# A change to a kernel

A Trainium2 kernel in Tile. Each change is traced through the code before it is run; then its result is given, and at the end why.

## The inputs

From the reference program:

~~~python
D_MODEL = 1024
BATCH = 1
SEQ = 256
DEPTH = 1
GRID_W = 64
CTX_LEN = 256
MLA_HEADS = 8
MLA_Q_RANK = 256
MLA_KV_RANK = 256
MLA_NOPE = 64
MLA_ROPE = 32
MLA_V = 64
MLA_SCALE = (MLA_NOPE + MLA_ROPE) ** -0.5
Q_BLOCK = 128
RET_HEADS = 4
RET_DK = 128
RET_DV = 128
RET_CHUNK = 128
D_FF = 2816
CONV_WIDTH = 3
ROPE_BASE = 10000.0
EPS = 1e-6
MLA_WIDTH = MLA_HEADS * MLA_V
RET_WIDTH = RET_HEADS * RET_DV
MIX_WIDTH = MLA_WIDTH + RET_WIDTH
IN_SIZES = (MLA_Q_RANK, MLA_KV_RANK, MLA_ROPE, RET_HEADS * RET_DK, RET_HEADS * RET_DK, RET_WIDTH, RET_WIDTH)
IN_SPLITS = tuple(int(v) for v in np.cumsum(IN_SIZES)[:-1])
IN_COLS = int(sum(IN_SIZES))
CHUNK = 64
D_MIX = D_MODEL
SWA_HEAD_DIM = 64
SWA_HEADS = (D_MIX // 2) // SWA_HEAD_DIM
SWA_KV_HEADS = 2
SWA_WIDTH = SWA_HEADS * SWA_HEAD_DIM
SWA_KV_WIDTH = SWA_KV_HEADS * SWA_HEAD_DIM
WINDOW = 128
WINDOW_CHUNKS = WINDOW // CHUNK
HGRN_HEAD_DIM = 128
HGRN_WIDTH = D_MIX - SWA_WIDTH
D_IN = sum(IN_SIZES_2)
MEM_LEN = 256
def setup_inputs(seed=0):
    out = dict(first_inputs(seed))
    for name, value in second_inputs(seed + 1).items():
        if name != "x":
            out[name + "_2"] = value
    return out
def setup_inputs(seed=0):
    import zlib
    import numpy as np
    out = dict(_drawn_inputs(seed))
    spreads = {}
    factors = {'g_norm1': 7.161,
     'g_q': 8.0,
     'g_kv': 8.0,
     'g_ret': 8.0,
     'g_norm2': 6.408,
     'conv_b': 6.005,
     'sinks_2': 64.0,
     'hgrn_lb_2': 5.966}
    for name, (base, spread) in spreads.items():
        noise = np.random.default_rng([zlib.crc32(name.encode()), seed]).standard_normal(out[name].shape)
        drawn = base * np.exp(spread * noise) if base else spread * noise
        out[name] = __import__('jax').numpy.asarray(drawn.astype(out[name].dtype))
    for name, factor in factors.items():
        out[name] = (out[name] * factor).astype(out[name].dtype)
    return out
~~~

## The kernel

This version passes the check below. Parts that the changes do not touch are left out, as marked.

~~~python
import math
from contextlib import ExitStack, nullcontext
import numpy as np
import concourse.bass as bass
import concourse.tile as tile
from concourse import mybir
F32 = mybir.dt.float32
F32R = mybir.dt.float32r
BF16 = mybir.dt.bfloat16
U32 = mybir.dt.uint32
AF = mybir.ActivationFunctionType
ALU = mybir.AluOpType
AX = mybir.AxisListType
PSUM = bass.MemoryType.PSUM
P = 128
T = 256
D = 1024
KD = D // P
FF = 2816
KF = FF // P
EPS = 1e-6
LAG = 6
GPS = [(g, k) for g in (2, 4, 3, 5) for k in range(8)]
PR = {}
FM_COLS = {}
_o = 0
for _n, _w in (("c", 8), ("c_ctx", 8), ("g_norm1", 8), ("g_norm2", 8), ("g_q", 2), ("g_kv", 2),
               ("conv0", 44), ("conv1", 44), ("conv2", 44), ("conv_b", 44), ("g_mem", 8),
               ("g_mix_pre", 8), ("g_x_pre", 8), ("g_ffn_pre", 8), ("lb0", 4), ("lb1", 4), ("b_sc1", 8)):
    FM_COLS[_n] = (_o, _o + _w)
    _o += _w
NFM = _o
ROW_COLS = {}
_o = 0
for _n, _w in (("g_ret", 512), ("onorm", 128), ("sinks", 8), ("ret_decay", 8), ("g_final", 1024),
               ("g_mix_post", 1024), ("g_x_post", 1024), ("g_ffn_post", 1024), ("b_ada", 6144)):
    ROW_COLS[_n] = (_o, _o + _w)
    _o += _w
NROW = _o
CST = {}
_o = 0
for _n, _w in (("ident", 128), ("mcos", 64), ("msin", 64), ("rcos", 128), ("rsin", 256), ("wexp", 4),
               ("rpos", 384), ("rneg", 384), ("ipos", 256)):
    CST[_n] = (_o, _o + _w)
# ... lines 45 to 53 left out
def body(tc, A, out):
    nc = tc.nc
    es = ExitStack()
    with es:
        _body(nc, tc, A, out, es)
def _body(nc, tc, A, out, es):
    pool = lambda name, bufs=1, **kw: es.enter_context(tc.tile_pool(name=name, bufs=bufs, **kw))
    hp = lambda n: tc.high_priority(offset=PR[n]) if PR.get(n) else nullcontext()
    def prio(n):
        def wrap(f):
            def g(*a, **k):
                with hp(n):
                    return f(*a, **k)
            return g
        return wrap
    cp = pool("cp")
    ps = pool("ps", space=PSUM)
    sm = pool("sm", bufs=3)
    per = pool("per")
    def acc_tile():
        return ps.tile([P, 512], F32, tag="acc", name="acc", bufs=4)
    def tr_tile():
        return ps.tile([P, 512], F32, tag="tr", name="tr", bufs=2)
    def at_tile():
        return ps.tile([P, 512], F32, tag="at", name="at", bufs=2)
    def small(w=1, tag="sm", bufs=None):
        kw = {} if bufs is None else {"bufs": bufs}
        return sm.tile([P, w], F32, tag=f"{tag}{w}", name=f"{tag}{w}", **kw)
    fm = cp.tile([P, NFM], F32, name="fm")
    nc.sync.dma_start(fm, A["fm"])
    FM = lambda n, i=None: (fm[:, FM_COLS[n][0]:FM_COLS[n][1]] if i is None
                            else fm[:, FM_COLS[n][0] + i:FM_COLS[n][0] + i + 1])
    def bc_row(dst, name, a=0, b=None):
        o, e = ROW_COLS[name]
        e = e if b is None else o + b
        o = o + a
        nc.sync.dma_start(dst, A["rows"][0:1, o:e].broadcast_to([P, e - o]))
    mhalf = cp.tile([P, 8], F32, name="mhalf")
    nc.vector.memset(mhalf, -0.5)
    ones = cp.tile([P, P], F32, name="ones")
    nc.vector.memset(ones, 1.0)
    ident = cp.tile([P, P], F32, name="ident")
    nc.sync.dma_start(ident, A["cst1"][:, 0:128])
    junk = cp.tile([P, 512], BF16, name="junk")
    def finish_rstd(ss, n, w=1, mul=None):
        r = small(w, "rs")
        nc.gpsimd.tensor_scalar(out=r, in0=ss, scalar1=1.0 / n, scalar2=EPS, op0=ALU.mult, op1=ALU.add)
        nc.gpsimd.tensor_tensor(out=r, in0=r, in1=mhalf[:, 0:w], op=ALU.pow)
        return r
    def rms(parts, n):
        parts = [p[:, i:min(i + 512, p.shape[-1])] for p in parts for i in range(0, p.shape[-1], 512)]
        ss = small(len(parts), "ss")
        for i, a in enumerate(parts):
            w = a.shape[-1]
            nc.scalar.activation(junk[:, 0:w], a, AF.Square, accum_out=ss[:, i:i + 1])
        if len(parts) > 1:
            s1 = small(1, "ss")
            nc.vector.tensor_tensor(out=s1, in0=ss[:, 0:1], in1=ss[:, 1:2], op=ALU.add)
            ss = s1
        return finish_rstd(ss, n)
    def split_from(h, l, src):
        nc.scalar.copy(h, src)
        nc.vector.tensor_tensor(out=l, in0=src, in1=h.bitcast(F32), op=ALU.subtract)
    def transpose_split(src, dh, dl, nblk):
        for b in range(0, nblk, 4):
            m = min(4, nblk - b)
            t = tr_tile()
            for j in range(m):
                nc.tensor.transpose(t[:, j * P:(j + 1) * P], src[:, (b + j) * P:(b + j + 1) * P], ident)
            tv = t[:, 0:m * P].rearrange("p (j n) -> p j n", j=m)
            split_from(dh[:, b:b + m, :], dl[:, b:b + m, :], tv)
    class Xt:
        def __init__(self, pl, tag, nk, n, bufs):
            self.h = pl.tile([P, nk, n], F32R, tag=tag + "h", name=tag + "h", bufs=bufs)
            self.l = pl.tile([P, nk, n], F32R, tag=tag + "l", name=tag + "l", bufs=bufs)
        def half(self, t):
            return self.h[:, :, t * P:(t + 1) * P], self.l[:, :, t * P:(t + 1) * P]
    def mm3(accs, xh, xl, wh, wl, first, last):
        for i, a in enumerate(accs):
            nc.tensor.matmul(a, lhsT=xh, rhs=wh[i], start=first, stop=False)
        for i, a in enumerate(accs):
            nc.tensor.matmul(a, lhsT=xh, rhs=wl[i], start=False, stop=False)
        for i, a in enumerate(accs):
            nc.tensor.matmul(a, lhsT=xl, rhs=wh[i], start=False, stop=last)
    class Weights:
        def __init__(self, pl, nraw, nsplit):
            self.base, self.nraw, self.nsplit = pl, nraw, nsplit
            self.ext, self.next, self.n = None, 0, 0
        def extend(self, pl, nsplit):
            self.ext, self.next, self.n = pl, nsplit, 0
        def raw(self):
            return self.base.tile([P, 1024], F32, tag="raw", name="raw", bufs=self.nraw)
        def pair(self):
            n = self.n
            self.n += 1
            late = self.ext is not None and (n // self.next) % 2
            pl, tag, bufs = (self.ext, "x", self.next) if late else (self.base, "w", self.nsplit)
            return [pl.tile([P, 1024], F32R, tag=tag + c, name=tag + c, bufs=bufs) for c in "hl"]
        def unit(self, ap, nk, width, gains=None):
            n = nk * width
            raw = self.raw()
# ... lines 155 to 172 left out
    class Unit:
        def __init__(self, W, ap, ks, width, gain=None):
            self.W, self.ap, self.ks, self.width, self.gain = W, ap, ks, width, gain
            self.t = None
        def get(self):
            if self.t is None:
                g = None if self.gain is None else [FM(self.gain, k) for k in self.ks]
                self.t = self.W().unit(self.ap, len(self.ks), self.width, g)
            return self.t
    def units_for(W, w, c0, width, K, gain=None):
        nk = max(1, min(K, 1024 // width))
        res = []
        for k in range(0, K, nk):
            res.append(Unit(W, w[k * P:(k + nk) * P, c0:c0 + width], list(range(k, k + nk)), width, gain))
        return res
    def gemm_unit(accs, xs, u, K):
        wh, wl = u.get()
        for j, k in enumerate(u.ks):
            o = j * u.width
            step = u.width if u.width <= 512 else 512
            whs = [wh[:, o + i:o + i + step] for i in range(0, u.width, step)]
            wls = [wl[:, o + i:o + i + step] for i in range(0, u.width, step)]
            mm3(accs, xs[0][:, k, :], xs[1][:, k, :], whs, wls, k == 0, k == K - 1)
    xr = [per.tile([P, D], F32, name=f"xr{t}") for t in range(2)]
    KV = lambda shape, dt=F32: per.tile(list(shape), dt, tag="kv", name="kv", bufs=4)
    kTm = [KV((P, 4, T)) for _ in range(2)]
    vm = [KV((P, D)) for _ in range(2)]
    A2 = per.tile([P, 8], F32, name="A2")
    B2 = per.tile([P, 8], F32, name="B2")
    XT = lambda: Xt(per, "xT", 8, T, 2)
    bct = lambda: per.tile([P, D], F32, tag="bc", name="bc", bufs=2)
    WP = Weights(pool("wp"), 5, 4)
    W = lambda: WP
    silc = cp.tile([P, 8, 2], F32, name="silc")
    nc.scalar.activation(silc.rearrange("p k s -> p s k"), fm[:, 0:16].rearrange("p (s k) -> p s k", s=2), AF.Silu)
    with ExitStack() as e1:
        p1 = lambda name, bufs=1: e1.enter_context(tc.tile_pool(name=name, bufs=bufs))
        s = p1("s1")
        S8 = lambda shape=(P, 8, T), dt=F32: s.tile(list(shape), dt, tag="s8", name="s8", bufs=4)
        S4 = lambda shape=(P, 1024), dt=F32: s.tile(list(shape), dt, tag="s4", name="s4", bufs=9)
        S2 = lambda shape=(P, 512), dt=F32: s.tile(list(shape), dt, tag="s2", name="s2", bufs=5)
        S1 = lambda shape=(P, 256), dt=F32: s.tile(list(shape), dt, tag="s1k", name="s1k", bufs=3)
        c1 = s.tile([P, NC1 - 128], F32, name="c1")
        C1 = lambda n: c1[:, CST[n][0] - 128:CST[n][1] - 128]
        memr = []
        for t in range(2):
            m = S4()
            nc.sync.dma_start(m, A["mem"][t * P:(t + 1) * P, :])
            memr.append(m)
        memT_h = S8(dt=F32R)
        memT_l = S8(dt=F32R)
        for t in range(2):
            r = rms([memr[t]], D)
            mn = S4()
            nc.scalar.activation(mn, memr[t], AF.Copy, scale=r)
            transpose_split(mn, memT_h[:, :, t * P:(t + 1) * P], memT_l[:, :, t * P:(t + 1) * P], 8)
        def ada_acc(g, eng=None):
            a = S4()
            nc.gpsimd.memset(a, 0.0)
            o = ROW_COLS["b_ada"][0] + g * 1024
            nc.sync.dma_start(a[0:1, :], A["rows"][0:1, o:o + 1024])
            return a
        def ada_unit(g, k, accs):
            raw = W().raw()
            nc.sync.dma_start(raw, A["w_ada"][k * P:(k + 1) * P, g * 1024:(g + 1) * 1024])
            if (g, k) in GPS:
                a, off = accs[0]
                nc.scalar.activation(raw, raw, AF.Copy, scale=silc[:, k, off:off + 1])
                nc.gpsimd.tensor_tensor(out=a, in0=a, in1=raw, op=ALU.add)
                return
            for a, off in accs:
                nc.vector.scalar_tensor_tensor(out=a, in0=raw, scalar=silc[:, k, off:off + 1], in1=a,
                                               op0=ALU.mult, op1=ALU.add)
        def ada_fm(acc, dst):
            for b in range(0, 8, 4):
                t = tr_tile()
                for j in range(4):
                    nc.tensor.matmul(t[:, j:j + 1], lhsT=acc[:, (b + j) * P:(b + j + 1) * P], rhs=ones[:, 0:1],
                                     start=True, stop=True)
                nc.vector.tensor_copy(dst[:, b:b + 4], t[:, 0:4])
        def ada_bc(acc, dst):
            for i in range(2):
                t = tr_tile()
                nc.tensor.matmul(t, lhsT=ones, rhs=acc[:, i * 512:(i + 1) * 512], start=True, stop=True)
                nc.scalar.copy(dst[:, i * 512:(i + 1) * 512], t)
        def scale_gain(dst, sc, gname):
            nc.vector.scalar_tensor_tensor(out=dst, in0=sc, scalar=1.0, in1=FM(gname), op0=ALU.add, op1=ALU.mult)
        acc0 = [ada_acc(0), ada_acc(0)]
        mem_steps = []
        for g in range(2):
            st = {}
            def k_step(u, i, g=g, st=st):
                if i == 0:
                    st["acc"] = [acc_tile(), acc_tile()]
                wh, wl = u.get()
                for j, k in enumerate(u.ks):
                    for wt, xt, fl in ((wh, memT_h, 0), (wh, memT_l, 1), (wl, memT_h, 2)):
                        for b in range(4):
                            nc.tensor.matmul(st["acc"][b // 2][:, (b % 2) * T:(b % 2 + 1) * T],
                                             lhsT=wt[:, j * 512 + b * P:j * 512 + (b + 1) * P],
                                             rhs=xt[:, k, :], start=k == 0 and fl == 0 and b % 2 == 0,
                                             stop=k == 7 and fl == 2, skip_group_check=True)
                if i == 3:
                    for b in range(2):
# ... lines 277 to 280 left out
        for g in range(2):
            st = {}
            def v_step(u, i, g=g, st=st):
                if i == 0:
                    st["acc"] = [acc_tile(), acc_tile()]
                for t in range(2):
                    sl = slice(t * P, (t + 1) * P)
                    gemm_unit([st["acc"][t]], (memT_h[:, :, sl], memT_l[:, :, sl]), u, 8)
                    if i == 3:
                        nc.scalar.copy(vm[t][:, g * 512:(g + 1) * 512], st["acc"][t])
            for i, u in enumerate(units_for(W, A["wv_x"], g * 512, 512, 8, "g_mem")):
                mem_steps.append(lambda u=u, i=i, f=v_step: f(u, i))
        xnT = S8()
        cnT = S8()
        @prio("nt")
        def norm_T(src, dst, t):
            r = rms([src], D)
            n = S4()
            nc.scalar.activation(n, src, AF.Copy, scale=r)
            for b in range(0, 8, 4):
                tt = tr_tile()
                for j in range(4):
                    nc.tensor.transpose(tt[:, j * P:(j + 1) * P], n[:, (b + j) * P:(b + j + 1) * P], ident)
                nc.scalar.copy(dst[:, b:b + 4, t * P:(t + 1) * P], tt.rearrange("p (j n) -> p j n", j=4))
        sc_ps = [at_tile() for _ in range(2)]
        def ada_pe(k):
            raw = W().raw()
            nc.sync.dma_start(raw, A["w_ada"][k * P:(k + 1) * P, 1024:2048])
            for i in range(2):
                nc.tensor.matmul(sc_ps[i][0:2, :], lhsT=silc[:, k, :], rhs=raw[:, i * 512:(i + 1) * 512],
                                 start=k == 0, stop=k == 7)
        n_mem = 0
        for i in range(16):
            if i == 3:
                for t in range(2):
                    nc.sync.dma_start(xr[t], A["x"][t * P:(t + 1) * P, :])
            if i == 6:
                ctxr = []
                for t in range(2):
                    m = S4()
                    nc.sync.dma_start(m, A["ctx"][t * P:(t + 1) * P, :])
                    ctxr.append(m)
            if i == 8:
                nc.sync.dma_start(c1, A["cst1"][:, 128:NC1])
            if i % 2 == 1:
                ada_unit(0, i // 2, [(acc0[0], 0), (acc0[1], 1)])
            else:
                ada_pe(i // 2)
            if i % 3 != 2 and n_mem < 10:
                mem_steps[n_mem]()
                n_mem += 1
            if i == 6:
                for t in range(2):
                    norm_T(xr[t], xnT, t)
            if i == 9:
                for t in range(2):
                    norm_T(ctxr[t], cnT, t)
        scr = S4((2, 1024))
        for i in range(2):
            nc.scalar.copy(scr[:, i * 512:(i + 1) * 512], sc_ps[i][0:2, :])
        sct = tr_tile()
        for k in range(8):
            nc.tensor.transpose(sct[:, 2 * k:2 * k + 2], scr[:, k * P:(k + 1) * P], ident[0:2, 0:2])
        sc1 = small(16, "sc1", 1)
        for i in range(2):
            nc.vector.tensor_tensor(out=sc1[:, i * 8:i * 8 + 8], in0=sct[:, 0:16].rearrange("p (k s) -> p k s", s=2)[:, :, i],
                                    in1=FM("b_sc1"), op=ALU.add)
        @prio("mod")
        def mod_split(xnT, acc_sh, sc, nm):
            sh = small(8, "mod" + nm, 1)
            ada_fm(acc_sh, sh)
            scale_gain(sc, sc, "g_norm1")
            X = XT()
            for k in range(8):
                if k % 2:
                    nc.scalar.activation(xnT[:, k, :], xnT[:, k, :], AF.Identity, scale=sc[:, k:k + 1],
                                         bias=sh[:, k:k + 1])
                else:
                    nc.vector.tensor_scalar(out=xnT[:, k, :], in0=xnT[:, k, :], scalar1=sc[:, k:k + 1],
                                            scalar2=sh[:, k:k + 1], op0=ALU.mult, op1=ALU.add)
                if k % 4 == 3:
                    q = slice(k - 3, k + 1)
                    split_from(X.h[:, q, :], X.l[:, q, :], xnT[:, q, :])
            return X
        hx = mod_split(xnT, acc0[0], sc1[:, 0:8], "x")
        for i in range(10, 16):
            mem_steps[i]()
        rdec = cp.tile([P, 8], F32, name="rdec")
        bc_row(rdec, "ret_decay")
        lg = cp.tile([P, 8], F32, name="lg")
        nc.scalar.activation(lg, rdec, AF.Exp)
        nc.vector.tensor_scalar(out=lg, in0=lg, scalar1=-1.0, scalar2=None, op0=ALU.mult)
        wst = cp.tile([P, 2, 2, 4], F32, name="wst")
# ... lines 374 to 377 left out
        nc.scalar.activation(wst, wst, AF.Exp)
        rqT = S4((P, 4, T))
        rkT = S4((P, 4, T))
        vx = S4((P, 2, 512))
        vc = S4((P, 2, 512))
        kcf = S4((P, 2, 512))
        kcb = S4((P, 2, 512))
        ada_queue = [(g, k) for g in (2, 4, 3, 5) for k in range(8)]
        ada_cur = {}
        gt1 = bct()
        gt2 = bct()
        def ada_tick(n=1):
            for _ in range(n):
                if not ada_queue:
                    return
                g, k = ada_queue.pop(0)
                if k == 0:
                    ada_cur[g] = ada_acc(g)
                ada_unit(g, k, [(ada_cur[g], 0)])
                if k == 7:
                    a = ada_cur[g]
                    if g == 2:
                        ada_bc(a, gt1)
                    elif g == 5:
                        ada_bc(a, gt2)
                    elif g == 3:
                        ada_fm(a, B2)
                    else:
                        ada_fm(a, A2)
                        scale_gain(A2, A2, "g_norm2")
        def proj(c0, width, toks, ticks=(1, 0), mid=None):
            us = units_for(W, A["w_in"], c0, width, 8)
            accs = [[acc_tile()] for _ in toks]
            for i, u in enumerate(us):
                for a, xs in zip(accs, toks):
                    gemm_unit([a[0][:, 0:width]], xs, u, 8)
                ada_tick(ticks[i % 2])
                if i == 1 and mid is not None:
                    mid()
            return [a[0] for a in accs]
        TX = [hx.half(0), hx.half(1)]
        hc = []
        @prio("rope")
        def ret_rope(acc, t, dstT):
            t1 = S2()
            t2 = S2()
            av = acc.rearrange("p (h s n) -> p h s n", h=4, s=2)
            t1v = t1.rearrange("p (h s n) -> p (h s) n", h=4, s=2)
            t2v = t2.rearrange("p (h s n) -> p h s n", h=4, s=2)
            cosb = C1("rcos")[:, t * 64:(t + 1) * 64].unsqueeze(1).broadcast_to([P, 8, 64])
            nc.vector.tensor_tensor(out=t1v, in0=acc.rearrange("p (h n) -> p h n", h=8), in1=cosb, op=ALU.mult)
            for sd in range(2):
                sn = C1("rsin")[:, t * 128 + sd * 64:t * 128 + (sd + 1) * 64].unsqueeze(1).broadcast_to([P, 4, 64])
                nc.vector.tensor_tensor(out=t2v[:, :, sd, :], in0=av[:, :, 1 - sd, :], in1=sn, op=ALU.mult)
            nc.vector.tensor_tensor(out=t1, in0=t1, in1=t2, op=ALU.add)
            tt = tr_tile()
            for h in range(4):
                nc.tensor.transpose(tt[:, h * P:(h + 1) * P], t1[:, h * P:(h + 1) * P], ident)
            nc.scalar.copy(dstT[:, :, t * P:(t + 1) * P], tt.rearrange("p (h n) -> p h n", h=4))
        accs = proj(544, 512, TX, mid=lambda: hc.append(mod_split(cnT, acc0[1], sc1[:, 8:16], "c")))
        TC = [hc[0].half(0), hc[0].half(1)]
        for t in range(2):
            ret_rope(accs[t], t, rqT)
        us = units_for(W, A["w_in"], 0, 544, 8)
        aq = [acc_tile() for _ in range(2)]
        akv = [acc_tile() for _ in range(2)]
        akc = [at_tile() for _ in range(2)]
        for u in us:
            wh, wl = u.get()
            k = u.ks[0]
            for t in range(2):
                xh, xl = TX[t][0][:, k, :], TX[t][1][:, k, :]
                mm3([aq[t][:, 0:256], akv[t][:, 0:288]], xh, xl, [wh[:, 0:256], wh[:, 256:544]],
                    [wl[:, 0:256], wl[:, 256:544]], k == 0, k == 7)
            for t in range(2):
                xh, xl = TC[t][0][:, k, :], TC[t][1][:, k, :]
                mm3([akc[t][:, 0:288]], xh, xl, [wh[:, 256:544]], [wl[:, 256:544]], k == 0, k == 7)
            ada_tick()
        cqT_h = S2((P, 2, T), F32R)
        cqT_l = S2((P, 2, T), F32R)
        ckT_h = S4((P, 2, 512), F32R)
        ckT_l = S4((P, 2, 512), F32R)
        rq_rs = []
        kpe = s.tile([P, 4, 32], F32, name="kpe")
        for t in range(2):
            cq = S1()
            nc.scalar.copy(cq, aq[t][:, 0:256])
            r = small(1, "rq", 2)
            ss = small(1, "ss")
            nc.scalar.activation(junk[:, 0:256], aq[t][:, 0:256], AF.Square, accum_out=ss)
            nc.gpsimd.tensor_scalar(out=r, in0=ss, scalar1=1.0 / 256, scalar2=EPS, op0=ALU.mult, op1=ALU.add)
            nc.gpsimd.tensor_tensor(out=r, in0=r, in1=mhalf[:, 0:1], op=ALU.pow)
            rq_rs.append(r)
            transpose_split(cq, cqT_h[:, :, t * P:(t + 1) * P], cqT_l[:, :, t * P:(t + 1) * P], 2)
        def rope32(dst, src, t, nh):
            cb = C1("mcos")[:, t * 32:(t + 1) * 32]
            sb = C1("msin")[:, t * 32:(t + 1) * 32]
            t1 = S1((P, nh, 32))
            t2 = S1((P, nh, 2, 2, 8))
            nc.vector.tensor_tensor(out=t1, in0=src, in1=cb.unsqueeze(1).broadcast_to([P, nh, 32]), op=ALU.mult)
            sv = src.rearrange("p h (r s e) -> p h r s e", r=2, s=2)
            sn = sb.rearrange("p (r s e) -> p r s e", r=2, s=2)
            for sd in range(2):
                nc.vector.tensor_tensor(out=t2[:, :, :, sd, :], in0=sv[:, :, :, 1 - sd, :],
                                        in1=sn[:, :, sd, :].unsqueeze(1).broadcast_to([P, nh, 2, 8]), op=ALU.mult)
            nc.vector.tensor_tensor(out=dst, in0=t1, in1=t2.rearrange("p h r s e -> p h (r s e)"), op=ALU.add)
# ... lines 484 to 545 left out
        SC = 96.0 ** -0.5
        O_TILE = tr_tile
        @prio("mla")
        def mla_half(t):
            o = O_TILE()
            sums = small(8, "sums")
            for h in range(8):
                sc = at_tile()
                nc.tensor.matmul(sc, lhsT=qTa[0:96, h, t * P:(t + 1) * P], rhs=kTa[h // 4][0:96, h % 4, :],
                                 start=True, stop=True)
                mx = small(1, "mx")
                nc.vector.tensor_reduce(out=mx, in_=sc, axis=AX.X, op=ALU.max)
                nc.vector.tensor_scalar(out=mx, in0=mx, scalar1=-SC, scalar2=None, op0=ALU.mult)
                pr = S2()
                nc.scalar.activation(pr, sc, AF.Exp, scale=SC, bias=mx, accum_out=sums[:, h:h + 1])
                tt = tr_tile()
                for j in range(4):
                    nc.tensor.transpose(tt[:, j * P:(j + 1) * P], pr[:, j * P:(j + 1) * P], ident)
                pT = S2()
                if h % 2:
                    nc.scalar.copy(pT, tt)
                else:
                    nc.vector.tensor_copy(pT, tt)
                for j in range(4):
                    nc.tensor.matmul(o[:, h * 64:(h + 1) * 64], lhsT=pT[:, j * P:(j + 1) * P],
                                     rhs=vkv[:, j, h * 64:(h + 1) * 64], start=j == 0, stop=j == 3)
            rc = small(8, "rc")
            nc.vector.reciprocal(rc, sums)
            os_ = S2()
            nc.vector.tensor_tensor(out=os_.rearrange("p (h e) -> p h e", h=8), in0=o.rearrange("p (h e) -> p h e", h=8),
                                    in1=rc.unsqueeze(2).broadcast_to([P, 8, 64]), op=ALU.mult)
            transpose_split(os_, oX.h[:, 0:4, t * P:(t + 1) * P], oX.l[:, 0:4, t * P:(t + 1) * P], 4)
        mla_half(0)
        accs = proj(1056, 512, TX + TC, (2, 1))
        for t in range(2):
            ret_rope(accs[t], t, rkT)
        for t in range(2):
            for d, dst in ((0, kcf), (1, kcb)):
                nc.vector.tensor_tensor(out=dst[:, t, :].rearrange("p (h e) -> p h e", h=4),
                                        in0=accs[2 + t].rearrange("p (h e) -> p h e", h=4),
                                        in1=wst[:, d, t, :].unsqueeze(2).broadcast_to([P, 4, P]), op=ALU.mult)
        accs = proj(1568, 512, TX + TC, (2, 1))
        for t in range(2):
            nc.scalar.copy(vx[:, t, :], accs[t])
        for t in range(2):
            nc.scalar.copy(vc[:, t, :], accs[2 + t])
        mla_half(1)
        KS = 128.0 ** -0.5
        yn = S4((P, 2, 512))
        cr = S4()
        nc.sync.dma_start(cr, A["cst1"][:, NC1:NCST1])
        ipos = cr[:, 768:1024]
        for h in range(4):
            hs = slice(h * P, (h + 1) * P)
            st = at_tile()
            for d, kc_ in ((0, kcf), (1, kcb)):
                for jc in range(2):
                    nc.tensor.matmul(st[:, d * P:(d + 1) * P], lhsT=kc_[:, jc, hs], rhs=vc[:, jc, hs],
                                     start=jc == 0, stop=jc == 1)
            sts = S1()
            nc.scalar.copy(sts, st[:, 0:256])
            qf = S1()
            qb = S1()
            nc.scalar.activation(qf, ipos, AF.Exp, scale=lg[:, h:h + 1])
            nc.vector.tensor_scalar(out=qb, in0=ipos, scalar1=-1.0, scalar2=float(T + 1), op0=ALU.mult, op1=ALU.add)
            nc.scalar.activation(qb, qb, AF.Exp, scale=lg[:, 4 + h:5 + h])
            nc.vector.tensor_tensor(out=qf, in0=qf, in1=rqT[:, h, :], op=ALU.mult)
# ... lines 613 to 615 left out
            nc.vector.scalar_tensor_tensor(out=ds_, in0=cr[:, 0:384], scalar=lg[:, h:h + 1], in1=ds_,
                                           op0=ALU.mult, op1=ALU.add)
            nc.scalar.activation(ds_, ds_, AF.Exp)
            at = at_tile()
            for jc in range(2):
                nc.tensor.matmul(at[:, jc * T:(jc + 1) * T], lhsT=rkT[:, h, jc * P:(jc + 1) * P], rhs=rqT[:, h, :],
                                 start=True, stop=True)
            aw = S2((P, 2, T))
            for jc in range(2):
                o = 128 - 128 * jc
                nc.vector.tensor_tensor(out=aw[:, jc, :], in0=at[:, jc * T:(jc + 1) * T],
                                        in1=ds_[:, o:o + T], op=ALU.mult)
            yp = acc_tile()
            bn = small(12, "bn", 2)
            mv = small(4, "mv", 2)
            for t in range(2):
                ts_ = slice(t * P, (t + 1) * P)
                y = yp[:, ts_]
                nc.tensor.matmul(y, lhsT=aw[:, 0, ts_], rhs=vx[:, 0, hs], start=True, stop=False)
                nc.tensor.matmul(y, lhsT=aw[:, 1, ts_], rhs=vx[:, 1, hs], start=False, stop=False)
                nc.tensor.matmul(y, lhsT=qf[:, ts_], rhs=sts[:, 0:P], start=False, stop=False)
                nc.tensor.matmul(y, lhsT=qb[:, ts_], rhs=sts[:, P:2 * P], start=False, stop=True)
            for t in range(2):
                nc.vector.bn_stats(out=bn[:, t * 6:t * 6 + 6], in_=yp[:, t * P:(t + 1) * P])
                nc.vector.bn_aggr(out=mv[:, t * 2:t * 2 + 2], in_=bn[:, t * 6:t * 6 + 6])
            rs = small(2, "grs", 2)
            nc.gpsimd.tensor_scalar(out=rs, in0=mv.rearrange("p (h s) -> p h s", s=2)[:, :, 1], scalar1=KS * KS,
                                    scalar2=EPS, op0=ALU.mult, op1=ALU.add)
            nc.gpsimd.tensor_tensor(out=rs, in0=rs, in1=mhalf[:, 0:2], op=ALU.pow)
            nc.gpsimd.tensor_scalar(out=rs, in0=rs, scalar1=KS, scalar2=None, op0=ALU.mult)
            for t in range(2):
                nc.vector.tensor_scalar(out=yn[:, t, hs], in0=yp[:, t * P:(t + 1) * P], scalar1=mv[:, 2 * t:2 * t + 1],
                                        scalar2=rs[:, t:t + 1], op0=ALU.subtract, op1=ALU.mult)
        gret = S2()
        bc_row(gret, "g_ret")
        accs = proj(2080, 512, TX, (2, 2))
        for t in range(2):
            gate = S2()
            nc.scalar.activation(gate, accs[t], AF.Silu)
            nc.vector.tensor_tensor(out=gate, in0=gate, in1=gret, op=ALU.mult)
            nc.vector.tensor_tensor(out=yn[:, t, :], in0=yn[:, t, :], in1=gate, op=ALU.mult)
            transpose_split(yn[:, t, :], oX.h[:, 4:8, t * P:(t + 1) * P], oX.l[:, 4:8, t * P:(t + 1) * P], 4)
        ada_tick(100)
    WP.extend(pool("wx"), 4)
    s2 = pool("s2")
    G4 = lambda shape=(P, 1024), dt=F32: s2.tile(list(shape), dt, tag="g4", name="g4", bufs=11)
    S2 = lambda shape=(P, 512), dt=F32: s2.tile(list(shape), dt, tag="t2", name="t2", bufs=3)
    c2 = s2.tile([P, NCST2], F32, name="c2")
    nc.sync.dma_start(c2, A["cst2"])
    C2 = lambda n: c2[:, CST2[n][0]:CST2[n][1]]
    shared = {}
    def once(name, f):
        if name not in shared:
            shared[name] = f()
        return shared[name]
    def drive(gens, lag):
        g0, g1 = gens
        n = 0
        live0 = live1 = True
        while live0 or live1:
            if live0:
                live0 = next(g0, "end") != "end"
            n += 1
            if live1 and (n > lag or not live0):
                live1 = next(g1, "end") != "end"
    def gemm(units, xs, K, nacc, width=512):
        accs = [acc_tile() for _ in range(nacc)]
        for u in units:
            gemm_unit([a[:, 0:width] for a in accs], xs, u, K)
            yield
        return accs
# ... lines 687 to 690 left out
        accs = yield from gemm(wout_units, oX.half(t), 8, 2)
# ... lines 692 to 715 left out
    drive([seg1(0), seg1(1)], LAG)
    def conv_block(acc, f, dst):
        nc.scalar.activation(dst, acc, AF.Identity, scale=FM("conv1", f), bias=FM("conv_b", f))
        nc.vector.scalar_tensor_tensor(out=dst[:, 1:T], in0=acc[:, 0:T - 1], scalar=FM("conv0", f),
                                       in1=dst[:, 1:T], op0=ALU.mult, op1=ALU.add)
        nc.vector.scalar_tensor_tensor(out=dst[:, 0:T - 1], in0=acc[:, 1:T], scalar=FM("conv2", f),
                                       in1=dst[:, 0:T - 1], op0=ALU.mult, op1=ALU.add)
    def ffn_up(g):
        width = 512 if g < 5 else 256
# ... lines 725 to 727 left out
        for part, dst in ((0, ya), (1, yg)):
# ... lines 729 to 751 left out
    def ffn_down(u, t, hT, accs):
        k = u.ks[0]
        hh, hl = hT[k // 4]
        sl = slice(t * P, (t + 1) * P)
        wh, wl = u.get()
        mm3(accs, hh[:, k % 4, sl], hl[:, k % 4, sl], [wh[:, 0:512], wh[:, 512:1024]],
            [wl[:, 0:512], wl[:, 512:1024]], k == 0, k == KF - 1)
# ... lines 759 to 778 left out
    def bc_once(name):
        if name not in bcs:
            bcs[name] = bct()
            bc_row(bcs[name], name)
        return bcs[name]
    onb = s2.tile([P, P], F32, name="onb")
    bc_row(onb, "onorm")
    snk = s2.tile([P, 8], F32, name="snk")
    bc_row(snk, "sinks")
    lbd = cp.tile([P, 8], F32, name="lbd")
    l0, l1 = FM("lb0"), FM("lb1")
    lmx = cp.tile([P, 4], F32, name="lmx")
# ... lines 791 to 796 left out
    lb = cp.tile([P, 4], F32, name="lb")
    lbm = cp.tile([P, 4], F32, name="lbm")
    nc.vector.tensor_tensor(out=lb, in0=lbd[:, 0:4], in1=lmx, op=ALU.mult)
    nc.vector.tensor_scalar(out=lbm, in0=lb, scalar1=-1.0, scalar2=1.0, op0=ALU.mult, op1=ALU.add)
    ATs = s2.tile([P, 512], F32, name="ATs")
    nc.gpsimd.memset(ATs, 0.0)
    def pair():
        g4 = G4()
        return g4[:, 0:512], g4[:, 512:1024]
    @prio("pn")
    def post_norm(t, accs, gname):
        r = rms(accs, D)
        g = bc_once(gname)
        for i in range(2):
            c = slice(i * 512, (i + 1) * 512)
            tmp = S2()
            nc.vector.scalar_tensor_tensor(out=tmp, in0=accs[i], scalar=r, in1=g[:, c], op0=ALU.mult, op1=ALU.mult)
            nc.vector.tensor_tensor(out=xr[t][:, c], in0=xr[t][:, c], in1=tmp, op=ALU.add)
    def state():
        a, b = G4(), G4()
        return ([a[:, 0:512], a[:, 512:1024], b[:, 0:512]], b[:, 512:768],
                b[:, 768:1024].rearrange("p (c n) -> p c n", c=2))
# ... lines 819 to 849 left out
        nc.scalar.activation(ks, d1, AF.Exp, scale=-1.0)
# ... lines 851 to 864 left out
        at = at_tile()
# ... lines 866 to 913 left out
    def hgrn3(t, yh, gh):
        ts_ = slice(t * P, (t + 1) * P)
        nc.vector.tensor_tensor(out=yh, in0=yh, in1=gh, op=ALU.mult)
        yX = once("yX", XT)
        transpose_split(yh, yX.h[:, 4:8, ts_], yX.l[:, 4:8, ts_], 4)
# ... lines 919 to 933 left out
        sums = small(8, "sums")
# ... lines 935 to 990 left out
        sums = small(4, "xsum")
# ... lines 992 to 1029 left out
        accs = dacc[t]
# ... lines 1031 to 1070 left out
        accs = yield from gemm(ones_w2["w_out"], shared["yX"].half(t), 8, 2)
# ... lines 1072 to 1076 left out
        accs = yield from gemm(ones_w2["wq"], u2.half(t), 8, 2)
        yield from xattn(t, accs, r)
        accs = yield from gemm(ones_w2["wo"], shared["oxX"].half(t), 8, 2)
# ... lines 1080 to 1099 left out
        accs = [acc_tile() for _ in range(2)]
# ... lines 1101 to 1110 left out
    def ang(p, dim):
        inv = (f(10000.0) ** (-np.arange(0, dim, 2, dtype=f) / f(dim))).astype(f)
        return (p.astype(f)[:, None] * inv[None, :]).astype(f)
# ... lines 1114 to 1136 left out
def _layout(I):
    g = lambda n: np.asarray(I[n])
    fmv = lambda a: a.reshape(-1, P).T
    lb = g("hgrn_lb_2")
    cw = g("conv_w")[0]
    fm = {"c": g("c"), "c_ctx": g("c_ctx"), "g_norm1": g("g_norm1"), "g_norm2": g("g_norm2"), "g_q": g("g_q"),
          "g_kv": g("g_kv"), "conv0": cw[0], "conv1": cw[1], "conv2": cw[2], "conv_b": g("conv_b"),
          "g_mem": g("g_mem_2"), "g_mix_pre": g("g_mix_pre_2"), "g_x_pre": g("g_x_pre_2"),
          "g_ffn_pre": g("g_ffn_pre_2"), "lb0": lb[0], "lb1": lb[1], "b_sc1": g("b_ada")[0, 1024:2048]}
    order = np.array([0, 4, 1, 5, 2, 6, 3, 7])
    rows = {"g_ret": g("g_ret"), "onorm": g("hgrn_onorm_2"), "sinks": g("sinks_2"),
            "ret_decay": g("ret_decay"), "g_final": g("g_final"), "g_mix_post": g("g_mix_post_2"),
            "g_x_post": g("g_x_post_2"), "g_ffn_post": g("g_ffn_post_2"), "b_ada": g("b_ada")}
    w_in2 = g("w_in_2")[0]
    qa = w_in2[:, :512].reshape(D, 8, 64)[:, order].reshape(D, 512)
    w_in2 = np.concatenate([qa, w_in2[:, 512:]], 1)
    ukv = g("w_ukv")[0].reshape(256, 8, 2, 64).transpose(0, 2, 1, 3).reshape(256, 1024)
    c1, c2 = _constants()
    arrays = {
        "fm": np.concatenate([fmv(fm[n]) for n in FM_COLS], 1),
        "rows": np.concatenate([rows[n].reshape(1, -1) for n in ROW_COLS], 1),
        "cst1": c1, "cst2": c2,
        "x": g("x")[0], "ctx": g("ctx")[0], "mem": g("mem_2")[0], "w_ada": g("w_ada")[0], "w_in": g("w_in")[0],
        "w_uq": g("w_uq")[0], "w_ukv": ukv, "w_out": g("w_out")[0], "w_up": g("w_up")[0], "w_down": g("w_down")[0],
        "w_in_2": w_in2, "w_out_2": g("w_out_2")[0], "wq_x": g("wq_x_2")[0], "wk_x": g("wk_x_2")[0], "wv_x": g("wv_x_2")[0],
# ... lines 1162 to 1164 left out
def kernel(**inputs):
# ... lines 1166 to 1170 left out
    for name, a in _layout(inputs).items():
        arrays[f"in_{name}_dram"] = a
        aps[name] = nc.dram_tensor(f"in_{name}_dram", a.shape, mybir.dt.from_np(a.dtype), kind="ExternalInput").ap()
    out = nc.dram_tensor("out_0_dram", (T, D), F32, kind="ExternalOutput").ap()
# ... lines 1175 to 1179 left out
~~~

## The check

Each version is built for the chip and then run in the instruction-level simulator with its race detector on. The run must end, and the outputs must be finite and agree with the reference within bounds. A version can fail by a data race, a semaphore race, a deadlock, NaN or inf, wrong values, a read of memory that it has not written, or a refusal by the build. The simulator fills memory that was never written with NaN and refuses most reads of bytes that still belong to an earlier tile. Tile gives a tile its slot at its first write; tiles of one tag take their slots in the order in which the code first writes them, while other ready work may be reordered; a deadlock over slots is found when the kernel is built.

## Change 1, to the kernel above

~~~diff
--- before.py
+++ after.py
@@ -20,20 +20,19 @@
 KF = FF // P
 EPS = 1e-6
 LAG = 6
-GPS = [(g, k) for g in (2, 4, 3, 5) for k in range(8)]
 PR = {}
 FM_COLS = {}
 _o = 0
 for _n, _w in (("c", 8), ("c_ctx", 8), ("g_norm1", 8), ("g_norm2", 8), ("g_q", 2), ("g_kv", 2),
                ("conv0", 44), ("conv1", 44), ("conv2", 44), ("conv_b", 44), ("g_mem", 8),
-               ("g_mix_pre", 8), ("g_x_pre", 8), ("g_ffn_pre", 8), ("lb0", 4), ("lb1", 4), ("b_sc1", 8)):
+               ("g_mix_pre", 8), ("g_x_pre", 8), ("g_ffn_pre", 8), ("lb0", 4), ("lb1", 4), ("b_sh1", 8), ("b_sc1", 8), ("b_sh2", 8), ("b_sc2", 8)):
     FM_COLS[_n] = (_o, _o + _w)
     _o += _w
 NFM = _o
 ROW_COLS = {}
 _o = 0
 for _n, _w in (("g_ret", 512), ("onorm", 128), ("sinks", 8), ("ret_decay", 8), ("g_final", 1024),
-               ("g_mix_post", 1024), ("g_x_post", 1024), ("g_ffn_post", 1024), ("b_ada", 6144)):
+               ("g_mix_post", 1024), ("g_x_post", 1024), ("g_ffn_post", 1024), ("b_gt1", 1024), ("b_gt2", 1024)):
     ROW_COLS[_n] = (_o, _o + _w)
     _o += _w
 NROW = _o
@@ -203,8 +202,6 @@
     bct = lambda: per.tile([P, D], F32, tag="bc", name="bc", bufs=2)
     WP = Weights(pool("wp"), 5, 4)
     W = lambda: WP
-    silc = cp.tile([P, 8, 2], F32, name="silc")
-    nc.scalar.activation(silc.rearrange("p k s -> p s k"), fm[:, 0:16].rearrange("p (s k) -> p s k", s=2), AF.Silu)
     with ExitStack() as e1:
         p1 = lambda name, bufs=1: e1.enter_context(tc.tile_pool(name=name, bufs=bufs))
         s = p1("s1")
@@ -213,6 +210,10 @@
         S2 = lambda shape=(P, 512), dt=F32: s.tile(list(shape), dt, tag="s2", name="s2", bufs=5)
         S1 = lambda shape=(P, 256), dt=F32: s.tile(list(shape), dt, tag="s1k", name="s1k", bufs=3)
         c1 = s.tile([P, NC1 - 128], F32, name="c1")
+        silc = s.tile([P, 8, 32], F32, name="silc")
+        nc.vector.memset(silc, 0.0)
+        nc.scalar.activation(silc[:, :, 0:2].rearrange("p k s -> p s k"), fm[:, 0:16].rearrange("p (s k) -> p s k", s=2),
+                             AF.Silu)
         C1 = lambda n: c1[:, CST[n][0] - 128:CST[n][1] - 128]
         memr = []
         for t in range(2):
@@ -226,38 +227,39 @@
             mn = S4()
             nc.scalar.activation(mn, memr[t], AF.Copy, scale=r)
             transpose_split(mn, memT_h[:, :, t * P:(t + 1) * P], memT_l[:, :, t * P:(t + 1) * P], 8)
-        def ada_acc(g, eng=None):
-            a = S4()
-            nc.gpsimd.memset(a, 0.0)
-            o = ROW_COLS["b_ada"][0] + g * 1024
-            nc.sync.dma_start(a[0:1, :], A["rows"][0:1, o:o + 1024])
-            return a
-        def ada_unit(g, k, accs):
+        def ada_unit(g, k, acc):
             raw = W().raw()
             nc.sync.dma_start(raw, A["w_ada"][k * P:(k + 1) * P, g * 1024:(g + 1) * 1024])
-            if (g, k) in GPS:
-                a, off = accs[0]
-                nc.scalar.activation(raw, raw, AF.Copy, scale=silc[:, k, off:off + 1])
-                nc.gpsimd.tensor_tensor(out=a, in0=a, in1=raw, op=ALU.add)
-                return
-            for a, off in accs:
-                nc.vector.scalar_tensor_tensor(out=a, in0=raw, scalar=silc[:, k, off:off + 1], in1=a,
-                                               op0=ALU.mult, op1=ALU.add)
-        def ada_fm(acc, dst):
-            for b in range(0, 8, 4):
-                t = tr_tile()
-                for j in range(4):
-                    nc.tensor.matmul(t[:, j:j + 1], lhsT=acc[:, (b + j) * P:(b + j + 1) * P], rhs=ones[:, 0:1],
-                                     start=True, stop=True)
-                nc.vector.tensor_copy(dst[:, b:b + 4], t[:, 0:4])
+            for q in range(4):
+                nc.tensor.matmul(acc[32 * q:32 * q + 32, 0:256], lhsT=silc[:, k, :], rhs=raw[:, q * 256:(q + 1) * 256],
+                                 start=k == 0, stop=k == 7)
+        def ada_rows(acc):
+            rows = S1()
+            nc.scalar.copy(rows, acc[:, 0:256])
+            return rows
+        def ada_fm(acc, bias, dst, ns=1):
+            rows = ada_rows(acc)
+            t = tr_tile()
+            for b in range(8):
+                q = 32 * (b // 2)
+                nc.tensor.transpose(t[:, 2 * b:2 * b + 2], rows[q:q + 2, (b % 2) * P:(b % 2 + 1) * P],
+                                    ident[q:q + 2, q:q + 2])
+            tv = t[:, 0:16].rearrange("p (k s) -> p k s", s=2)
+            for i in range(ns):
+                nc.vector.tensor_tensor(out=dst[:, 8 * i:8 * i + 8], in0=tv[:, :, i], in1=FM(bias), op=ALU.add)
         def ada_bc(acc, dst):
+            rows = ada_rows(acc)
             for i in range(2):
                 t = tr_tile()
-                nc.tensor.matmul(t, lhsT=ones, rhs=acc[:, i * 512:(i + 1) * 512], start=True, stop=True)
-                nc.scalar.copy(dst[:, i * 512:(i + 1) * 512], t)
+                for j in range(2):
+                    q = 32 * (2 * i + j)
+                    nc.tensor.matmul(t[:, j * 256:(j + 1) * 256], lhsT=ones[q:q + 1, :], rhs=rows[q:q + 1, :],
+                                     start=True, stop=True)
+                d = dst[:, i * 512:(i + 1) * 512]
+                nc.vector.tensor_tensor(out=d, in0=d, in1=t, op=ALU.add)
         def scale_gain(dst, sc, gname):
             nc.vector.scalar_tensor_tensor(out=dst, in0=sc, scalar=1.0, in1=FM(gname), op0=ALU.add, op1=ALU.mult)
-        acc0 = [ada_acc(0), ada_acc(0)]
+        ada0 = [at_tile(), at_tile()]
         mem_steps = []
         for g in range(2):
             st = {}
@@ -302,13 +304,6 @@
                 for j in range(4):
                     nc.tensor.transpose(tt[:, j * P:(j + 1) * P], n[:, (b + j) * P:(b + j + 1) * P], ident)
                 nc.scalar.copy(dst[:, b:b + 4, t * P:(t + 1) * P], tt.rearrange("p (j n) -> p j n", j=4))
-        sc_ps = [at_tile() for _ in range(2)]
-        def ada_pe(k):
-            raw = W().raw()
-            nc.sync.dma_start(raw, A["w_ada"][k * P:(k + 1) * P, 1024:2048])
-            for i in range(2):
-                nc.tensor.matmul(sc_ps[i][0:2, :], lhsT=silc[:, k, :], rhs=raw[:, i * 512:(i + 1) * 512],
-                                 start=k == 0, stop=k == 7)
         n_mem = 0
         for i in range(16):
             if i == 3:
@@ -322,10 +317,7 @@
                     ctxr.append(m)
             if i == 8:
                 nc.sync.dma_start(c1, A["cst1"][:, 128:NC1])
-            if i % 2 == 1:
-                ada_unit(0, i // 2, [(acc0[0], 0), (acc0[1], 1)])
-            else:
-                ada_pe(i // 2)
+            ada_unit(1 - i % 2, i // 2, ada0[1 - i % 2])
             if i % 3 != 2 and n_mem < 10:
                 mem_steps[n_mem]()
                 n_mem += 1
@@ -335,21 +327,14 @@
             if i == 9:
                 for t in range(2):
                     norm_T(ctxr[t], cnT, t)
-        scr = S4((2, 1024))
+        sh1 = small(16, "sh1", 1)
+        sc1 = small(16, "sc1", 1)
+        ada_fm(ada0[1], "b_sc1", sc1, 2)
+        ada_fm(ada0[0], "b_sh1", sh1, 2)
         for i in range(2):
-            nc.scalar.copy(scr[:, i * 512:(i + 1) * 512], sc_ps[i][0:2, :])
-        sct = tr_tile()
-        for k in range(8):
-            nc.tensor.transpose(sct[:, 2 * k:2 * k + 2], scr[:, k * P:(k + 1) * P], ident[0:2, 0:2])
-        sc1 = small(16, "sc1", 1)
-        for i in range(2):
-            nc.vector.tensor_tensor(out=sc1[:, i * 8:i * 8 + 8], in0=sct[:, 0:16].rearrange("p (k s) -> p k s", s=2)[:, :, i],
-                                    in1=FM("b_sc1"), op=ALU.add)
+            scale_gain(sc1[:, 8 * i:8 * i + 8], sc1[:, 8 * i:8 * i + 8], "g_norm1")
         @prio("mod")
-        def mod_split(xnT, acc_sh, sc, nm):
-            sh = small(8, "mod" + nm, 1)
-            ada_fm(acc_sh, sh)
-            scale_gain(sc, sc, "g_norm1")
+        def mod_split(xnT, sh, sc):
             X = XT()
             for k in range(8):
                 if k % 2:
@@ -362,7 +347,7 @@
                     q = slice(k - 3, k + 1)
                     split_from(X.h[:, q, :], X.l[:, q, :], xnT[:, q, :])
             return X
-        hx = mod_split(xnT, acc0[0], sc1[:, 0:8], "x")
+        hx = mod_split(xnT, sh1[:, 0:8], sc1[:, 0:8])
         for i in range(10, 16):
             mem_steps[i]()
         rdec = cp.tile([P, 8], F32, name="rdec")
@@ -382,36 +367,41 @@
         vc = S4((P, 2, 512))
         kcf = S4((P, 2, 512))
         kcb = S4((P, 2, 512))
-        ada_queue = [(g, k) for g in (2, 4, 3, 5) for k in range(8)]
-        ada_cur = {}
         gt1 = bct()
         gt2 = bct()
-        def ada_tick(n=1):
-            for _ in range(n):
-                if not ada_queue:
-                    return
-                g, k = ada_queue.pop(0)
-                if k == 0:
-                    ada_cur[g] = ada_acc(g)
-                ada_unit(g, k, [(ada_cur[g], 0)])
-                if k == 7:
-                    a = ada_cur[g]
-                    if g == 2:
-                        ada_bc(a, gt1)
-                    elif g == 5:
-                        ada_bc(a, gt2)
-                    elif g == 3:
-                        ada_fm(a, B2)
-                    else:
-                        ada_fm(a, A2)
-                        scale_gain(A2, A2, "g_norm2")
-        def proj(c0, width, toks, ticks=(1, 0), mid=None):
+        bc_row(gt1, "b_gt1")
+        bc_row(gt2, "b_gt2")
+        def ada_done(g, acc):
+            if g == 2:
+                ada_bc(acc, gt1)
+            elif g == 5:
+                ada_bc(acc, gt2)
+            elif g == 3:
+                ada_fm(acc, "b_sh2", B2)
+            else:
+                ada_fm(acc, "b_sc2", A2)
+                scale_gain(A2, A2, "g_norm2")
+        class Ada:
+            def __init__(self, g, mk):
+                self.g, self.mk, self.k, self.acc = g, mk, 0, None
+            def tick(self, n=1):
+                for _ in range(n):
+                    if self.k == 8:
+                        return
+                    if self.k == 0:
+                        self.acc = self.mk()
+                    ada_unit(self.g, self.k, self.acc)
+                    self.k += 1
+                    if self.k == 8:
+                        ada_done(self.g, self.acc)
+        def proj(c0, width, toks, ada=None, mid=None):
             us = units_for(W, A["w_in"], c0, width, 8)
             accs = [[acc_tile()] for _ in toks]
             for i, u in enumerate(us):
                 for a, xs in zip(accs, toks):
                     gemm_unit([a[0][:, 0:width]], xs, u, 8)
-                ada_tick(ticks[i % 2])
+                if ada is not None:
+                    ada.tick(2)
                 if i == 1 and mid is not None:
                     mid()
             return [a[0] for a in accs]
@@ -434,7 +424,7 @@
             for h in range(4):
                 nc.tensor.transpose(tt[:, h * P:(h + 1) * P], t1[:, h * P:(h + 1) * P], ident)
             nc.scalar.copy(dstT[:, :, t * P:(t + 1) * P], tt.rearrange("p (h n) -> p h n", h=4))
-        accs = proj(544, 512, TX, mid=lambda: hc.append(mod_split(cnT, acc0[1], sc1[:, 8:16], "c")))
+        accs = proj(544, 512, TX, mid=lambda: hc.append(mod_split(cnT, sh1[:, 8:16], sc1[:, 8:16])))
         TC = [hc[0].half(0), hc[0].half(1)]
         for t in range(2):
             ret_rope(accs[t], t, rqT)
@@ -452,7 +442,6 @@
             for t in range(2):
                 xh, xl = TC[t][0][:, k, :], TC[t][1][:, k, :]
                 mm3([akc[t][:, 0:288]], xh, xl, [wh[:, 256:544]], [wl[:, 256:544]], k == 0, k == 7)
-            ada_tick()
         cqT_h = S2((P, 2, T), F32R)
         cqT_l = S2((P, 2, T), F32R)
         ckT_h = S4((P, 2, 512), F32R)
@@ -576,7 +565,7 @@
                                     in1=rc.unsqueeze(2).broadcast_to([P, 8, 64]), op=ALU.mult)
             transpose_split(os_, oX.h[:, 0:4, t * P:(t + 1) * P], oX.l[:, 0:4, t * P:(t + 1) * P], 4)
         mla_half(0)
-        accs = proj(1056, 512, TX + TC, (2, 1))
+        accs = proj(1056, 512, TX + TC, Ada(2, at_tile))
         for t in range(2):
             ret_rope(accs[t], t, rkT)
         for t in range(2):
@@ -584,7 +573,7 @@
                 nc.vector.tensor_tensor(out=dst[:, t, :].rearrange("p (h e) -> p h e", h=4),
                                         in0=accs[2 + t].rearrange("p (h e) -> p h e", h=4),
                                         in1=wst[:, d, t, :].unsqueeze(2).broadcast_to([P, 4, P]), op=ALU.mult)
-        accs = proj(1568, 512, TX + TC, (2, 1))
+        accs = proj(1568, 512, TX + TC, Ada(4, at_tile))
         for t in range(2):
             nc.scalar.copy(vx[:, t, :], accs[t])
         for t in range(2):
@@ -592,6 +581,7 @@
         mla_half(1)
         KS = 128.0 ** -0.5
         yn = S4((P, 2, 512))
+        a3 = Ada(3, tr_tile)
         cr = S4()
         nc.sync.dma_start(cr, A["cst1"][:, NC1:NCST1])
         ipos = cr[:, 768:1024]
@@ -625,6 +615,7 @@
                 o = 128 - 128 * jc
                 nc.vector.tensor_tensor(out=aw[:, jc, :], in0=at[:, jc * T:(jc + 1) * T],
                                         in1=ds_[:, o:o + T], op=ALU.mult)
+            a3.tick(2)
             yp = acc_tile()
             bn = small(12, "bn", 2)
             mv = small(4, "mv", 2)
@@ -648,14 +639,13 @@
                                         scalar2=rs[:, t:t + 1], op0=ALU.subtract, op1=ALU.mult)
         gret = S2()
         bc_row(gret, "g_ret")
-        accs = proj(2080, 512, TX, (2, 2))
+        accs = proj(2080, 512, TX, Ada(5, at_tile))
         for t in range(2):
             gate = S2()
             nc.scalar.activation(gate, accs[t], AF.Silu)
             nc.vector.tensor_tensor(out=gate, in0=gate, in1=gret, op=ALU.mult)
             nc.vector.tensor_tensor(out=yn[:, t, :], in0=yn[:, t, :], in1=gate, op=ALU.mult)
             transpose_split(yn[:, t, :], oX.h[:, 4:8, t * P:(t + 1) * P], oX.l[:, 4:8, t * P:(t + 1) * P], 4)
-        ada_tick(100)
     WP.extend(pool("wx"), 4)
     s2 = pool("s2")
     G4 = lambda shape=(P, 1024), dt=F32: s2.tile(list(shape), dt, tag="g4", name="g4", bufs=11)
@@ -1142,11 +1132,13 @@
     fm = {"c": g("c"), "c_ctx": g("c_ctx"), "g_norm1": g("g_norm1"), "g_norm2": g("g_norm2"), "g_q": g("g_q"),
           "g_kv": g("g_kv"), "conv0": cw[0], "conv1": cw[1], "conv2": cw[2], "conv_b": g("conv_b"),
           "g_mem": g("g_mem_2"), "g_mix_pre": g("g_mix_pre_2"), "g_x_pre": g("g_x_pre_2"),
-          "g_ffn_pre": g("g_ffn_pre_2"), "lb0": lb[0], "lb1": lb[1], "b_sc1": g("b_ada")[0, 1024:2048]}
+          "g_ffn_pre": g("g_ffn_pre_2"), "lb0": lb[0], "lb1": lb[1], "b_sh1": g("b_ada")[0, 0:1024], "b_sc1": g("b_ada")[0, 1024:2048],
+          "b_sh2": g("b_ada")[0, 3072:4096], "b_sc2": g("b_ada")[0, 4096:5120]}
     order = np.array([0, 4, 1, 5, 2, 6, 3, 7])
     rows = {"g_ret": g("g_ret"), "onorm": g("hgrn_onorm_2"), "sinks": g("sinks_2"),
             "ret_decay": g("ret_decay"), "g_final": g("g_final"), "g_mix_post": g("g_mix_post_2"),
-            "g_x_post": g("g_x_post_2"), "g_ffn_post": g("g_ffn_post_2"), "b_ada": g("b_ada")}
+            "g_x_post": g("g_x_post_2"), "g_ffn_post": g("g_ffn_post_2"), "b_gt1": g("b_ada")[0, 2048:3072],
+            "b_gt2": g("b_ada")[0, 5120:6144]}
     w_in2 = g("w_in_2")[0]
     qa = w_in2[:, :512].reshape(D, 8, 64)[:, order].reshape(D, 512)
     w_in2 = np.concatenate([qa, w_in2[:, 512:]], 1)
~~~

### Trace

1. The diff, hunk by hunk.
- `GPS` goes. `fm` gains `b_sh1`, `b_sh2`, `b_sc2`; `rows` swaps `b_ada` for `b_gt1`, `b_gt2`.
- `silc` moves from `cp` to `s1`, becomes [128, 8, 32], is zeroed, and Silu fills columns 0:2.
- `ada_unit` becomes four matmuls into PSUM quadrants. `ada_rows` (tag `s1k`), `ada_fm` and `ada_bc` are rewritten (tag `tr`). `ada0` takes two `at` tiles.
- `sc_ps` and `ada_pe` go; the 16-trip loop alternates groups 1 and 0.
- `sh1` and `sc1` are [128, 16]; `mod_split` receives them.
- `gt1` and `gt2` are preloaded with bias; class `Ada` replaces the queue.
- Groups 2, 4 and 5 tick inside `proj` on `at`; group 3 ticks in the retention loop on `tr`.
- `_layout` slices `b_ada`.

2. `silc`. `nc.vector.memset(silc, 0.0)` writes every byte before the Silu write to `[:, :, 0:2]`. Column 0 is `c`, column 1 is `c_ctx`, and columns 2 to 31 are zero. Every reader lies inside `e1`, so the tile is alive for all of them.

3. `ada_unit`: are the operands legal, and do the groups disturb each other? `lhsT=silc[:, k, :]` is [128, 32], `rhs` is [128, 256], and the output is `acc[32*q:32*q+32, 0:256]`, starting at partition 0, 32, 64 or 96. The Trainium skill, TensorE: Matmul & The Clock Gate, allows tile positions at those four starts, with the output's start partition as the column tile. Four groups are open in one bank, each with `start=k == 0`. The Trainium skill, PSUM — Partial Sum Buffer, states that such a start clears only the bank's quadrants that the matmul writes, so q = 1 leaves the bits of q = 0 set. All four contract over rows 0 to 127, so they are column tiles of the same row tile. Trip k = 0 overwrites, trips 1 to 7 add.

4. The loop. i = 0 gives g = 1, k = 0; i = 1 gives g = 0, k = 0; i = 8 gives g = 1, k = 4; i = 15 gives g = 0, k = 7. `ada0[1]` holds columns 1024:2048 (scale) and `ada0[0]` holds 0:1024 (shift). They fill both `at` slots, and the printed steps in the loop use only `acc` and `tr`. All 128 partitions of columns 0:256 are written, so `ada_rows` copies written data.

5. `ada_fm` indices. Partition 32q+s, column n of `rows` holds feature 256q+n of stream s. Block b takes quadrant b//2 and columns (b%2)·128: b = 0 gives features 0 to 127, b = 3 gives 384 to 511, b = 7 gives 896 to 1023. `tv[:, :, i]` selects stream i, and the layout matches `fmv`. `ident[q:q+2, q:q+2]` is a 2×2 identity on the same start partition as `rows[q:q+2]`. The values are right in program order.

6. `ada_fm` bank use: who writes `t`? One `tr_tile()` is one 2 KiB bank. The eight transposes read their operands from these partitions:
- b = 0, 1: start 0, output `t[:, 0:4]`
- b = 2, 3: start 32, output `t[:, 4:8]`
- b = 4, 5: start 64, output `t[:, 8:12]`
- b = 6, 7: start 96, output `t[:, 12:16]`

The start partition of the operands sets the row tile, so these are four different row tiles. Each output spans 128 partitions, so all four write every quadrant of the same bank. The removed code read `scr[:, ...]` and `ident[0:2, 0:2]`, always row tile 0.

7. Does anything order b = 1 against b = 2? The PSUM page states that different row tiles may not access one bank at the same time, that software must synchronise them, and that two such writes were measured to raise the collision error or to give wrong sums. The TensorE page gives matmuls program order in start and end, but shows different row tiles overlapping with starts about 4 ns apart. Tile gives two TensorE instructions queue order only, which is not enough across row tiles. All eight transposes depend on the same `nc.scalar.copy(rows, ...)` and on `ident`, so they become ready together. Their output columns are disjoint, and no other engine touches `t` until the `tensor_tensor` after the loop. No line puts a completion wait between b = 1 and b = 2. This is an unordered bank conflict on TensorE, first met in `ada_fm(ada0[1], "b_sc1", sc1, 2)`.

8. `ada_bc` repeats the pattern. For i = 0, j = 0 uses `ones[0:1]` and `rows[0:1]` into `t[:, 0:256]`, and j = 1 uses start 32 into `t[:, 256:512]`. For i = 1 the starts are 64 and 96. Each `t` receives two row tiles back to back with 256 fp32 columns each. The values map correctly, since quadrant 2i+j lands at columns 512i+256j, and `bc_row` writes `d` before the add reads it. The conflict recurs for groups 2 and 5.

9. Tick counts. Width 512 gives nk = 2 and four units, and `tick(2)` four times reaches k = 8. The retention loop has four heads with `tick(2)`, also 8. All four groups finish without `ada_tick(100)`, so `gt1`, `gt2`, `A2` and `B2` are written.

10. Slots of `at` and `tr`. `Ada(2)` and `Ada(4)` each take an `at` slot after `mla_half(0)` has written its score tiles, whose readers do not depend on the new work. `a3` holds one `tr` slot from head 0 to head 3, and the printed retention code takes no other `tr` tile. In `ada_done(3)` the accumulator is released by the `ada_rows` copy, and `t` can take the second slot in any case. Lines 613 to 615 are left out.

11. Slots of `s1k`, 3 buffers. At head 3, `sts`, `qf` and `qb` hold all three, and `a3.tick(2)` asks for a fourth, `rows`. Can a slot free? The three are released by the `y` matmuls, written after the tick. Those need `aw`, `vx` and an `acc` slot, none of which depends on `rows`. The transposes that need `rows` come earlier in the code, but ready work may be reordered, so the `y` matmuls can run first and free a slot. The `tr` tiles after it wait on `t`, which then proceeds. No cycle follows from the printed lines.

12. Removed blocks and space. The `ada_acc` tiles leave `s4`, which lowers its demand, and their readers go with them. `silc` adds 1024 bytes per partition, `fm` 96 and `sh1` 64, which is small growth. PSUM stays at 4 + 2 + 2 = 8 banks. The new VectorE adds take one PSUM and one SBUF input, both starting at partition 0.

13. Weighing. The arithmetic, the initial writes and the slot counts close. The fault that stands is that of steps 7 and 8: writes from different row tiles into one PSUM bank with only queue order between them, present on every schedule and met first in the first `ada_fm` call. A refusal at build of the row-tile operands or of that bank sharing, and a slot deadlock at step 11, are possible but not shown by the printed lines. The forecast is a PSUM bank conflict reported as a data race.

Verdict before the run: it fails with a data race (chance of passing: 17 in 100).

### Result

The version failed with a data race.

~~~text
PsumBankConflict: PSUM bank conflict (core 0): PE WRITE(tr_653) and the earlier PE WRITE(tr_653) both use PSUM bank 0, partitions 0-31, and nothing orders them: the earlier instruction is PE instruction #330 and engine PE is only synchronized with PE instructions through #324. PSUM collision: two Tensor Engine matmuls from different row tiles (stationary operands at SBUF partitions 0 and 32, tiling mode 32x128) write the same PSUM bank quadrant (partitions 0-127 and 0-127) without ordering. The PE array runs different row tiles of one tiling mode concurrently; on trn2 this is NRT error 1004 (PSUM_COLLISION) at 4 or more fp32 columns per matmul and silently wrong sums at 1-2 columns.
Prior Instruction I-655 :  PE Matmult out=[dt.float32@tr_653_set+2:[[512, 128], [1, 2]]] in=[dt.float32@ident_73_set:[[128, 2], [1, 2]], dt.float32@s1k_651_set+128:[[256, 2], [1, 128]]] start_tensor_calc=True stop_tensor_calc=True is_transpose=True tile_size=(32, 128) tile_position=(0, 0) 
Current Instruction I-656 :  PE Matmult out=[dt.float32@tr_653_set+4:[[512, 128], [1, 2]]] in=[dt.float32@ident_73_set+4128:[[128, 2], [1, 2]], dt.float32@s1k_651_set+8192:[[256, 2], [1, 128]]] start_tensor_calc=True stop_tensor_calc=True is_transpose=True tile_size=(32, 128) tile_position=(32, 0) 
~~~

## Trying a fix

Steps 6 and 7 found it: I-655 and I-656 are the transposes b = 1 and b = 2 into `tr_653`, with stationary partitions 0 and 32 and only queue order between them. Step 8's `ada_bc` has the same slip. `ada_fm` needs one row tile; `ada_bc` needs one bank per row tile.

~~~diff
--- before.py
+++ after.py
@@ -241,21 +241,19 @@
             rows = ada_rows(acc)
             t = tr_tile()
-            for b in range(8):
-                q = 32 * (b // 2)
-                nc.tensor.transpose(t[:, 2 * b:2 * b + 2], rows[q:q + 2, (b % 2) * P:(b % 2 + 1) * P],
-                                    ident[q:q + 2, q:q + 2])
-            tv = t[:, 0:16].rearrange("p (k s) -> p k s", s=2)
+            for h in range(2):
+                nc.tensor.transpose(t[:, h * P:(h + 1) * P], rows[:, h * P:(h + 1) * P], ident)
+            tv = t[:, 0:256].rearrange("p (h q s) -> p h q s", h=2, q=4)
             for i in range(ns):
-                nc.vector.tensor_tensor(out=dst[:, 8 * i:8 * i + 8], in0=tv[:, :, i], in1=FM(bias), op=ALU.add)
+                nc.vector.tensor_tensor(out=dst[:, 8 * i:8 * i + 8].rearrange("p (q h) -> p q h", h=2),
+                                        in0=tv[:, :, :, i].rearrange("p h q -> p q h"),
+                                        in1=FM(bias).rearrange("p (q h) -> p q h", h=2), op=ALU.add)
         def ada_bc(acc, dst):
             rows = ada_rows(acc)
-            for i in range(2):
+            for j in range(4):
                 t = tr_tile()
-                for j in range(2):
-                    q = 32 * (2 * i + j)
-                    nc.tensor.matmul(t[:, j * 256:(j + 1) * 256], lhsT=ones[q:q + 1, :], rhs=rows[q:q + 1, :],
-                                     start=True, stop=True)
-                d = dst[:, i * 512:(i + 1) * 512]
-                nc.vector.tensor_tensor(out=d, in0=d, in1=t, op=ALU.add)
+                q = 32 * j
+                nc.tensor.matmul(t[:, 0:256], lhsT=ones[q:q + 1, :], rhs=rows[q:q + 1, :], start=True, stop=True)
+                d = dst[:, j * 256:(j + 1) * 256]
+                nc.vector.tensor_tensor(out=d, in0=d, in1=t[:, 0:256], op=ALU.add)
         def scale_gain(dst, sc, gname):
             nc.vector.scalar_tensor_tensor(out=dst, in0=sc, scalar=1.0, in1=FM(gname), op0=ALU.add, op1=ALU.mult)
~~~

Both transposes in `ada_fm` now span all 128 rows, which `ada_unit` wrote; column 128h+32q+s holds block 2q+h of stream s, as the views select. In `ada_bc` each row tile has its own `tr` tile, and a reused slot waits for the add that read it. Four `tr` tiles replace two, so slot order is the new risk, beside faults that the first one hid. Neither outweighs the direct cure. Chance of passing: 84 in 100.

The patched version passed the check.

The run confirms that the patched version passes the check; it was not run on a chip. The patch cures the fault: `ada_fm` uses one row tile, and `ada_bc` puts each row tile in its own `tr` tile. It gives up the paired 512-column add, and with two `tr` slots the third matmul waits for an earlier add. The `ada_bc` hunk was not tested alone. No other printed place needs mending.

## Why change 1 failed

The deciding rule, from the Trainium skill, PSUM — Partial Sum Buffer: different row tiles must not write one bank at once, and software must synchronise them. Before the change, the `sct` transposes shared a bank but all used row tile 0, and the matmuls of `ada_bc` took full 128-partition operands.

A chip would be harmed where the writes overlap: at two fp32 columns, page and message both give silently wrong sums.

The trace in hindsight. Step 7 decided it, on the table of step 6. The message names the tiles and the instructions, not the call; `ada_fm(ada0[1], "b_sc1", sc1, 2)` is likely, being first in the code. The result settles both open doubts of step 13: the build accepted the row-tile operands and found no slot deadlock. Step 11 rested on the check's statement that ready work may be reordered, applied to the `y` matmuls, and steps 10 and 11 also on left-out lines of the retention loop; the patched version keeps those lines. The conflict of step 8 was never reached by the failing run. The patched version keeps the four row tiles there but separates their writes.

To carry over. When TensorE reads operand slices starting at partitions 0, 32, 64 or 96, as it does here with results that were packed into PSUM quadrants, list the operand start partition of each matmul or transpose that writes one PSUM tile. Different starts of one tiling mode whose outputs touch the same 32-partition quadrant of one bank need a wait or an explicit drain, separate tiles, or operands on one start partition, such as full 128-partition operands.
